# A change to a kernel

A Trainium2 kernel in Tile. Each change is traced through the code before it is run; then its result is given, and at the end why.

## The inputs

From the reference program:

~~~python
D_MODEL = 1024
BATCH = 1
SEQ = 512
DEPTH = 1
CHUNK = 128
RET_HEADS = 4
RET_DK = 128
RET_DV = 256
RET_QK_W = RET_HEADS * RET_DK
RET_V_W = RET_HEADS * RET_DV
SGU_GROUPS = 4
SGU_W = 1024
SGU_GW = SGU_W // SGU_GROUPS
D_FF = 2816
CONV_W = 3
ROPE_BASE = 10000.0
EPS = 1e-6
IN_SPLITS = (RET_QK_W, RET_QK_W, RET_V_W, RET_V_W, SGU_W, SGU_W, D_MODEL, D_MODEL)
IN_W = sum(IN_SPLITS)
kernel_name = "hybrid_retention_sgu_convffn_block"
_drawn_inputs = setup_inputs
def setup_inputs(seed: int = 0) -> dict:
    key = jax.random.key(seed)
    ks = jax.random.split(key, 20)
    f32 = jnp.float32
    nrm = lambda k, shape, s: jax.random.normal(k, shape, f32) * s
    gamma0 = 1.0 - 2.0 ** (-5.0 - np.arange(RET_HEADS, dtype=np.float32))
    logit0 = jnp.asarray(np.log(gamma0) - np.log1p(-gamma0), f32)
    return {
        "x": nrm(ks[0], (BATCH, SEQ, D_MODEL), 1.0),
        "g_pre_mix": 1.0 + nrm(ks[1], (D_MODEL,), 0.05),
        "w_in": nrm(ks[2], (D_MODEL, IN_W), D_MODEL ** -0.5),
        "ret_decay_logit": logit0[None, :] + nrm(ks[3], (2, RET_HEADS), 0.1),
        "sgu_ln_g": 1.0 + nrm(ks[4], (SGU_W,), 0.05),
        "sgu_ln_b": nrm(ks[5], (SGU_W,), 0.02),
        "w_spatial": nrm(ks[6], (SGU_GROUPS, CHUNK, CHUNK), CHUNK ** -0.5),
        "b_spatial": nrm(ks[7], (SGU_GROUPS, CHUNK), 0.02),
        "w_ret_o": nrm(ks[8], (RET_V_W, D_MODEL), RET_V_W ** -0.5),
        "w_sgu_o": nrm(ks[9], (SGU_W, D_MODEL), SGU_W ** -0.5),
        "w_out": nrm(ks[10], (D_MODEL, D_MODEL), D_MODEL ** -0.5),
        "g_post_mix": 1.0 + nrm(ks[11], (D_MODEL,), 0.05),
        "g_pre_ffn": 1.0 + nrm(ks[12], (D_MODEL,), 0.05),
        "w_up": nrm(ks[13], (D_MODEL, 2 * D_FF), D_MODEL ** -0.5),
        "conv_w": nrm(ks[14], (CONV_W, 2 * D_FF), CONV_W ** -0.5),
        "conv_b": nrm(ks[15], (2 * D_FF,), 0.02),
        "w_down": nrm(ks[16], (D_FF, D_MODEL), D_FF ** -0.5),
        "g_post_ffn": 1.0 + nrm(ks[17], (D_MODEL,), 0.05),
    }
def setup_inputs(seed=0):
    import zlib
    import numpy as np
    out = dict(_drawn_inputs(seed))
    spreads = {}
    factors = {'sgu_ln_b': 4.193, 'b_spatial': 4.633, 'conv_b': 3.396}
    for name, (base, spread) in spreads.items():
        noise = np.random.default_rng([zlib.crc32(name.encode()), seed]).standard_normal(out[name].shape)
        drawn = base * np.exp(spread * noise) if base else spread * noise
        out[name] = __import__('jax').numpy.asarray(drawn.astype(out[name].dtype))
    for name, factor in factors.items():
        out[name] = (out[name] * factor).astype(out[name].dtype)
    return out
~~~

## The kernel

This version passes the check below. Parts that the changes do not touch are left out, as marked.

~~~python
from contextlib import ExitStack, nullcontext
import numpy as np
import concourse.bass as bass
import concourse.tile as tile
from concourse import mybir
from concourse.masks import make_identity
from concourse._compat import with_exitstack
F32 = mybir.dt.float32
F32R = mybir.dt.float32r
AF = mybir.ActivationFunctionType
ALU = mybir.AluOpType
P = 128
D = 1024
S = 512
NT = S // P
KD = D // P
DFF = 2816
NF = DFF // P
H = 4
DK = 128
DV = 256
EPS = 1e-6
NW = 146
U0, GATE0, GATE1 = 32, 40, 72
LOOK = 4
NBLK = 60
WARM = 18
RES_OUT = 6
DOWN0 = NW - NF
DP = 9
WHOLE = NF - 2 * DP
EAGER = 5
WIDE = 7
ADDED = (0, 2)
UP0 = DOWN0 - 2 * NF
EARLY = 4
COUPLES = [(i, i + 1) for i in range(4, 20, 2)]
PRE, LNG, LNB = 0, 8, 16
CW, CB = 24, 24 + 3 * 2 * NF
DEC = CB + 2 * NF
NPAR = DEC + 8
@with_exitstack
def tile_block(ctx: ExitStack, tc, xT, x, wall, par, cs, wsp, bsp, gpost, gpre, gffn, out):
    nc = tc.nc
    sb = ctx.enter_context(tc.tile_pool(name="sb", bufs=1))
    pp = ctx.enter_context(tc.tile_pool(name="pp", bufs=8, space=bass.MemoryType.PSUM))
    dp_ = ctx.enter_context(tc.tile_pool(name="dp", bufs=1, space=bass.MemoryType.DRAM))
    uid = [0]
    def nm(s):
        uid[0] += 1
        return f"{s}_{uid[0]}"
    def blk(dt=F32, n="blk", shape=(P, S)):
        return sb.tile(list(shape), dt, tag="blk", bufs=NBLK, name=nm(n))
    def two(dt=F32R, n="two"):
        return sb.tile([P, 2 * S], dt, tag="two", bufs=8, name=nm(n))
    def tmp(n="tmp", shape=(P, S)):
        return sb.tile(list(shape), F32, tag="tmp", bufs=6, name=nm(n))
    def halves(n):
        return [blk(n=n), blk(n=n)]
    def small(n, w, bufs=2):
        return sb.tile([P, w], F32, tag=n, bufs=bufs, name=nm(n))
    def ps(shape=(P, S)):
        return pp.tile(list(shape), F32, tag="ps", name=nm("ps"))
    def const(n, shape):
        return sb.tile(list(shape), F32, tag=n, bufs=1, name=n)
    def copy(o, i):
        nc.scalar.activation(out=o, in_=i, func=AF.Copy)
    def as32(t):
        return t.bitcast(F32)
    def split(hi, lo, src):
        copy(hi, src)
        return nc.vector.tensor_sub(lo, src, as32(hi))
    RES1 = NW - 22 - 44
    RES0 = RES1 - RES_OUT
    FORMS = ("B11", "B21", "T1", "T2", "T3", "T4", "B22")
    units = []
    i = 0
    while i < NW:
# ... lines 79 to 82 left out
        elif GATE0 <= i < GATE1:
            units += pair[:4] + [("blk", i + 2)] + pair[4:] + [("blk", i + 3)]
            i += 4
        elif i == UP0 + 2 * COUPLES[0][0]:
            for a, b in COUPLES:
                pair = [(f, UP0 + 2 * a) for f in FORMS]
                units += pair[:4] + [("blk", UP0 + 2 * b)] + pair[4:] + [("blk", UP0 + 2 * b + 1)]
            i = UP0 + 2 * COUPLES[-1][1] + 2
        elif i == DOWN0:
            for _ in range(2):
# ... lines 93 to 97 left out
        else:
            units.append(("blk", i))
            i += 1
    w_ready, w_pos, w_held, w_raw, w_low, w_behind = {}, [0, 0], [0], {}, {}, []
    def raw_tile():
        return sb.tile([P, 1024], F32, tag="raw", bufs=4, name=nm("raw"))
    def slot(n, at=0, w=1024):
        return sb.tile([P, 1088], F32R, tag="w4", bufs=9, name=nm(n))[:, at : at + w]
    def w_block(i):
        raw = raw_tile() if i else raw0
        resident = RES0 <= i < RES1
        if i > 0:
            nc.sync.dma_start(raw, wall[i])
        if resident:
            hi, lo = [], []
            for c in range(2):
                h_, l_ = blk(F32R, "wh"), blk(F32R, "wl")
                split(h_, l_, raw[:, c * S : (c + 1) * S])
                hi.append(h_)
                lo.append(l_)
        else:
            at = 48 if i >= DOWN0 else 16 if UP0 <= i < UP0 + EARLY else 0
            hi, lo = slot("wh", at), slot("wl", at)
            if i == 0:
                pieces = [slice(0, P), slice(P, S), slice(S, 2 * S)]
                for f in pieces:
                    if f.start:
                        nc.sync.dma_start(raw[:, f], wall[i, :, f])
                    (nc.vector.tensor_copy if f.start == 0 else copy)(hi[:, f], raw[:, f])
                for f in pieces:
                    nc.vector.tensor_sub(lo[:, f], raw[:, f], as32(hi[:, f]))
            else:
                split(hi, lo, raw)
        return hi, lo
    def w_form(form, i):
        if form == "B11":
# ... lines 134 to 144 left out
        elif form == "T4":
            nc.gpsimd.tensor_tensor(out=w_raw["T4"], in0=w_raw["T2"], in1=w_raw["B21"], op=ALU.add)
        w = slot("wf", 0, 1088)
        head = form in FORMS[:4]
        at = S + 16 if (i == GATE0 if head else i == U0) or U0 < i < GATE0 else S + 48
        hi, lo = w[:, at : at + S], w[:, 16 : S + 16]
        split(hi, lo, w_raw[form])
        return hi, lo
    def w_down(form, i):
        if form == "q":
# ... lines 155 to 167 left out
        w = 768 if form == "q" else 1024
        hi, lo = slot("dh", 16 if i == DOWN0 else 48, w), slot("dl", 48, w)
        if w_behind:
            copy(hi, raw)
            with tc.issue_after(w_behind[0]):
                nc.vector.tensor_sub(lo, raw, as32(hi))
        else:
            w_low[form, i] = split(hi, lo, raw).ins
        return hi, lo
    def w_unit(u):
        return w_block(u[1]) if u[0] == "blk" else (w_down if u[0] in "qt" else w_form)(*u)
    def w_size(u):
        return 2 if u[0] in ("blk", "q", "t") else 1
    def w_next():
        u = units[w_pos[1]]
        w_ready[w_pos[1]] = w_unit(u)
        w_pos[1] += 1
        return w_size(u)
    def w_get(look=LOOK, most=99):
        i = w_pos[0]
        w_pos[0] += 1
        room = 2 * look + (2 if w_size(units[i]) == 2 else 0)
        n = sum(w_size(u) for u in units[i : w_pos[1]])
        while w_pos[1] < len(units) and (w_pos[1] <= i or n + w_size(units[w_pos[1]]) <= min(most, max(room, 9 if look == LOOK else 0))):
            n += w_next()
        return w_ready.pop(i)
    def mm3(o, ah, al, bh, bl, start, stop):
        nc.tensor.matmul(o, ah, bh, start=start, stop=False)
        nc.tensor.matmul(o, ah, bl, start=False, stop=False)
        nc.tensor.matmul(o, al, bh, start=False, stop=stop)
    part = const("part", [P, NPAR + 16])[:, :NPAR]
    nc.scalar.dma_start(part, par)
    raw0 = raw_tile()
    nc.scalar.dma_start(raw0[:, 0:P], wall[0, :, 0:P])
    wact = const("wact", [P, 16])
    warm = blk(n="warm", shape=(P, P))
    nc.vector.memset(warm, 0.0)
    w16 = warm.bitcast(mybir.dt.bfloat16)
    copy(wact, warm[:, 0:16])
    def col(i):
        return part[:, i : i + 1]
    xh, xl, xp2, xg = [], [], [], {}
    def load_x(k):
        t = tmp("xT")
        nc.sync.dma_start(t, xT[k])
        if k % 2 == 0:
            xp2.append((two(n="xh"), two(n="xl")))
        h_, l_ = (a[:, k % 2 * S : (k % 2 + 1) * S] for a in xp2[-1])
        nc.scalar.activation(out=h_, in_=t, func=AF.Copy, scale=col(PRE + k))
        xh.append(h_)
        xl.append(l_)
        return t
    def x_low(k, t):
        nc.vector.scalar_tensor_tensor(
            out=xl[k], in0=t, scalar=col(PRE + k), in1=as32(xh[k]), op0=ALU.mult, op1=ALU.subtract
        )
    def x_scaled(k, t):
        xg[k] = blk(n="xg")
        nc.scalar.activation(out=xg[k], in_=t, func=AF.Copy, scale=col(PRE + k))
    hold = raw_tile()
    nc.vector.memset(hold[:, 0:16], 0.0)
    qk = [ps() for _ in range(8)]
    for _ in range(WARM):
        nc.tensor.matmul(qk[7][:, 0 : 2 * P], w16[:, 0:P], w16, start=True, stop=True)
    xts = []
    for k in range(KD):
        xt = load_x(k)
        xts.append(xt)
        if k:
            x_low(k, xt)
        if k == 2:
            copy(hold[:, 0:16], as32(xl[1])[:, 0:16])
        wh, wl = w_get(1 if k < 4 else LOOK)
        if k == 0:
            x_low(k, xt)
            for half in range(2):
                for a, b in ((wh, xh), (wl, xh), (wh, xl)):
                    for m in range(4 * half, 4 * half + 4):
                        nc.tensor.matmul(
                            qk[m], a[:, m * P : (m + 1) * P], b[0], start=a is wh and b is xh, stop=False
                        )
            continue
        if k > 1 and (k - 2) % 4 < 2:
            x_scaled(k - 2, xts[k - 2])
        for m in range(8):
            c = slice(m * P, (m + 1) * P)
            mm3(qk[m], wh[:, c], wl[:, c], xh[k], xl[k], False, k == KD - 1)
    T0, T1 = slice(0, 256), slice(256, 512)
    forms = {n: [] for n in ("S1", "S2", "S3", "S4")}
    def x_forms(k, a=None, b=None, forms=forms):
        a, b = a or xg[k], b or xg[k + 4]
        s_ = blk(n="xs")
        nc.vector.tensor_sub(s_[:, T0], a[:, T1], b[:, T1])
        nc.vector.tensor_sub(s_[:, T1], s_[:, T0], a[:, T0])
        nc.vector.tensor_sub(a[:, T0], a[:, T0], a[:, T1])
        nc.vector.tensor_add(a[:, T1], b[:, T0], s_[:, T1])
        for names, s_ in (("S1", "S2"), s_), (("S3", "S4"), a):
            h_, l_ = blk(F32R, "sh"), blk(F32R, "sl")
            split(h_, l_, s_)
            for n, t in zip(names, (T0, T1)):
                forms[n].append((h_[:, t], l_[:, t]))
    ident = const("ident", [P, P])
    make_identity(nc, ident)
    ones = const("ones", [P, P])
    nc.gpsimd.memset(ones, 1.0)
    wst = blk(n="wst")
    nhalf = const("nhalf", [P, 16])
    nc.gpsimd.memset(nhalf, -0.5)
    def rsqrt(o, v, scale, w):
        t = small("rs", 16, 4)
        nc.gpsimd.tensor_scalar(
            out=t[:, :w], in0=v, scalar1=scale, scalar2=EPS, op0=ALU.mult, op1=ALU.add
        )
        nc.gpsimd.tensor_tensor(out=o, in0=t[:, :w], in1=nhalf[:, :w], op=ALU.pow)
    ss = const("ss", [P, 16])
    for t in range(NT):
        for n in range(2):
            xt = blk(n="x0")
            nc.sync.dma_start(xt, x[t, :, n * S : (n + 1) * S])
            nc.scalar.activation(
                out=xt, in_=xt, func=AF.Square, accum_out=ss[:, 4 * n + t : 4 * n + t + 1]
            )
    nc.vector.tensor_add(ss[:, :NT], ss[:, :NT], ss[:, NT : 2 * NT])
    rstd = const("rstd", [P, NT])
    rsqrt(rstd, ss[:, :NT], 1.0 / D, NT)
    for k in range(2):
        x_forms(k)
    lgt = part[:, DEC : DEC + 8]
    la, lb, lc, lg = (const(n, [P, 8]) for n in ("la", "lb", "lc", "lg"))
    v = nc.vector
    v.tensor_scalar(out=la, in0=lgt, scalar1=-1.0, scalar2=None, op0=ALU.mult)
    v.tensor_tensor(out=la, in0=la, in1=lgt, op=ALU.min)
    nc.scalar.activation(out=la, in_=la, func=AF.Exp)
    v.tensor_scalar(out=lb, in0=la, scalar1=2.0, scalar2=None, op0=ALU.add)
    v.reciprocal(out=lb, in_=lb)
    v.tensor_mul(la, la, lb)
    v.tensor_mul(lb, la, la)
    v.tensor_scalar(out=lc, in0=lb, scalar1=1.0 / 21, scalar2=None, op0=ALU.mult)
    for c in range(19, 1, -2):
        v.scalar_tensor_tensor(
            out=lc, in0=lc, scalar=1.0 / c, in1=lb, op0=ALU.add, op1=ALU.mult
        )
    v.scalar_tensor_tensor(out=lc, in0=lc, scalar=1.0, in1=la, op0=ALU.add, op1=ALU.mult)
    v.tensor_scalar(out=lg, in0=lgt, scalar1=0.0, scalar2=None, op0=ALU.min)
    v.scalar_tensor_tensor(
        out=lg, in0=lc, scalar=-2.0, in1=lg, op0=ALU.mult, op1=ALU.add
    )
    v.tensor_scalar(out=lg[:, 4:8], in0=lg[:, 4:8], scalar1=-1.0, scalar2=None, op0=ALU.mult)
    raw = []
    for m in range(8):
        t = blk(n="qkraw")
        if m % 2:
            nc.vector.tensor_copy(t, qk[m])
        else:
            copy(t, qk[m])
        raw.append(t)
    rb = ps()
    for t in range(NT):
        nc.tensor.matmul(
            rb[:, t * P : (t + 1) * P],
            rstd[:, t : t + 1].to_broadcast([P, P]),
            ident,
            start=True,
            stop=True,
        )
    rbc = blk(n="rbc")
# ... lines 334 to 340 left out
    def iota(o, pattern, base, mult):
        nc.gpsimd.iota(
            o, pattern=pattern, base=base, channel_multiplier=mult,
            allow_small_or_imprecise_dtypes=True,
        )
    (dp, dn), (xp, xn) = halves("dd"), halves("xx")
    def clip(o, i, op):
        v.tensor_scalar(out=o, in0=i, scalar1=0.0, scalar2=None, op0=op)
    iota(dp.rearrange("p (i n) -> p i n", i=2), [[-P, 2], [1, 256]], 0, -1)
    clip(dn, dp, ALU.min)
    clip(dp, dp, ALU.max)
    iota(xp, [[1, S]], -255, 0)
    iota(xn, [[1, S]], -256, 0)
    clip(xp, xp, ALU.max)
    clip(xn, xn, ALU.min)
    ze = const("ze", [P, NT])
    iota(ze[:, 0:2], [[-P, 2]], 255, -1)
    iota(ze[:, 2:4], [[-P, 2]], 0, -1)
    zt = const("zt", [P, H, NT])
    for h in range(H):
        v.tensor_scalar(out=zt[:, h, 0:2], in0=ze[:, 0:2], scalar1=lg[:, h : h + 1], scalar2=None, op0=ALU.mult)
        v.tensor_scalar(out=zt[:, h, 2:4], in0=ze[:, 2:4], scalar1=lg[:, 4 + h : 5 + h], scalar2=None, op0=ALU.mult)
    nc.scalar.activation(out=zt, in_=zt, func=AF.Exp)
    v.tensor_scalar(out=zt, in0=zt, scalar1=DK ** -0.5, scalar2=None, op0=ALU.mult)
    def powers(o, p, n, h):
        v.tensor_scalar(out=o, in0=p, scalar1=lg[:, h : h + 1], scalar2=None, op0=ALU.mult)
        v.scalar_tensor_tensor(
            out=o, in0=n, scalar=lg[:, 4 + h : 5 + h], in1=o, op0=ALU.mult, op1=ALU.add
        )
        nc.scalar.activation(out=o, in_=o, func=AF.Exp)
        return o
    def rotary(m):
        a, b = blk(n="rot"), tmp("rb")
        v.tensor_mul(a, raw[m], cosr)
        v.tensor_mul(b[0:64], raw[m][64:128], sinr[64:128])
        v.tensor_mul(b[64:128], raw[m][0:64], sinr[0:64])
        v.tensor_add(a, a, b)
        return a
    def parts(src, n):
        h_, l_ = blk(F32R, n), blk(F32R, n)
        split(h_, l_, src)
        return h_, l_
    hd = {}
    def prep(h):
        k = rotary(4 + h)
        kp = parts(k, "k")
        q = rotary(h)
        qp = parts(q, "q")
        xi = powers(tmp("xi"), xp, xn, h)
        v.tensor_mul(q, q, xi)
        hd[h] = [qp, kp, parts(q, "qx"), k]
    def k_rows(h):
        k = hd[h][3]
        p = ps()
        for t in range(NT):
            nc.tensor.transpose(p[:, t * P : (t + 1) * P], k[:, t * P : (t + 1) * P], ident)
        kt = tmp("kt")
        v.tensor_mul(
            kt.rearrange("p (t d) -> p t d", t=NT),
            p.rearrange("p (t d) -> p t d", t=NT),
            zt[:, h, :, None].to_broadcast([P, NT, P]),
        )
        hd[h][3] = parts(kt, "kz")
    def t_group():
        acc = [ps() for _ in range(NT)]
        for kp in range(4):
            wh, wl = w_get()
            for t in range(NT):
                c = slice(t * P, (t + 1) * P)
                for kk in range(2):
                    k = 2 * kp + kk
                    f = slice(kk * S, (kk + 1) * S)
                    nc.tensor.matmul(acc[t], xh[k][:, c], wh[:, f], start=k == 0, stop=False)
                    nc.tensor.matmul(acc[t], xh[k][:, c], wl[:, f], start=False, stop=False)
                    nc.tensor.matmul(acc[t], xl[k][:, c], wh[:, f], start=False, stop=k == KD - 1)
            yield acc
    vh, vl = {}, {}
    def v_evac(acc, nh):
        for t in range(NT):
            h_, l_ = blk(F32R, "vh"), blk(F32R, "vl")
            nc.scalar.activation(out=h_, in_=acc[t], func=AF.Copy, scale=rstd[:, t : t + 1])
            v.scalar_tensor_tensor(
                out=l_, in0=acc[t], scalar=rstd[:, t : t + 1], in1=as32(h_),
                op0=ALU.mult, op1=ALU.subtract,
            )
            vh[t, nh], vl[t, nh] = h_, l_
# ... lines 427 to 430 left out
    o_sb = {}
    mv = const("mv", [P, NT, H, 2])
    orstd = const("orstd", [P, H, NT])
    def scores(h):
        (qh, ql), (kh, kl) = hd[h][:2]
        dec = powers(tmp("dec"), dp, dn, h)
        sm = []
        for c in range(2):
            s = ps()
            n = slice(c * 256, (c + 1) * 256)
            for i in range(2):
                m = slice((2 * c + i) * P, (2 * c + i + 1) * P)
                mm3(s[:, i * 256 : (i + 1) * 256], kh[:, m], kl[:, m], qh[:, n], ql[:, n], True, True)
            m = tmp("sm")
            v.scalar_tensor_tensor(
                out=m, in0=s, scalar=DK ** -0.5, in1=dec, op0=ALU.mult, op1=ALU.mult
            )
            sm.append(parts(m, "sm"))
        return sm
    def states(h):
        nh, e = h // 2, slice((h % 2) * DV, (h % 2 + 1) * DV)
        kh, kl = hd[h][3]
        s = ps()
        for d in range(2):
            for i in range(2):
                t = 2 * d + i
                c = slice(t * P, (t + 1) * P)
                mm3(s[:, d * DV : (d + 1) * DV], kh[:, c], kl[:, c], vh[t, nh][:, e], vl[t, nh][:, e],
                    i == 0, i == 1)
        return parts(s, "st")
    def values(h, sm, st):
        nh, e = h // 2, slice((h % 2) * DV, (h % 2 + 1) * DV)
        xh_, xl_ = hd[h][2]
# ... lines 464 to 492 left out
    svz = {}
    sst = const("sst", [P, NT, 2, 6])
    smv = const("smv", [P, NT, 2])
    srstd = const("srstd", [P, NT])
    def sv_evac(acc, nh):
        for t in range(NT):
            z = blk(n="sv")
            nc.scalar.activation(
                out=z, in_=acc[t], func=AF.Gelu_apprx_tanh, scale=rstd[:, t : t + 1]
            )
            v.bn_stats(out=sst[:, t, nh, :], in_=z)
            svz[t, nh] = z
        if nh == 1:
            for t in range(NT):
                v.bn_aggr(out=smv[:, t, :], in_=sst[:, t].rearrange("p a b -> p (a b)"))
            rsqrt(srstd, smv[:, :, 1], 1.0, NT)
    def sv_norm():
        for t in range(NT):
            for q in range(2):
                z = svz[t, q]
                v.tensor_scalar(
                    out=z, in0=z, scalar1=smv[:, t, 0:1], scalar2=srstd[:, t : t + 1],
                    op0=ALU.subtract, op1=ALU.mult,
                )
    ogh, ogl = [], []
    def transposed(src, hi, lo):
        for f in range(4):
            p = ps()
            for t in range(NT):
                nc.tensor.transpose(p[:, t * P : (t + 1) * P], src[t][:, f * P : (f + 1) * P], ident)
            h_, l_ = blk(F32R, "gh"), blk(F32R, "gl")
            split(h_, l_, p)
            hi.append(h_)
            lo.append(l_)
    def g_evac(acc, nh):
        for t in range(NT):
            g = tmp("g")
            nc.scalar.activation(out=g, in_=acc[t], func=AF.Silu, scale=rstd[:, t : t + 1])
            v.tensor_mul(o_sb[t, nh], o_sb[t, nh], g)
    def g_turn(nh):
        transposed([o_sb[t, nh] for t in range(NT)], ogh, ogl)
    for h in range(H):
        gen = t_group()
        k_rows(h)
        sm = scores(h)
        acc = next(gen)
        st = states(h)
        next(gen)
        if h + 1 < H:
            prep(h + 1)
        values(h, sm, st)
        for _ in gen:
            pass
        (v_evac, sv_evac, sv_evac, g_evac)[h](acc, (1, 0, 1, 0)[h])
    for n, acc in enumerate(t_group()):
        if n == 0:
            g_turn(0)
# ... lines 550 to 557 left out
    def f_block(ah, al, n, between=None):
        wh, wl = w_get()
        o = ps()
        for k in range(n):
            if between and k == n // 2:
                between()
            c = slice(k * P, (k + 1) * P)
            mm3(o, wh[:, c], wl[:, c], ah[k], al[k], k == 0, k == n - 1)
        return o
    def x_act(k, t):
        return xh[k][:, t], xl[k][:, t]
    class Pair:
        def __init__(self, func, alloc, act=x_act, forms=forms, scale=None):
            self.func, self.t, self.scale = func, [alloc(), alloc()], scale
            self.act, self.forms = act, forms
            self.b = [ps() for _ in range(3)]
        def product(self, b, act, first, w=None):
            wh, wl = w or w_get()
            o = self.b[b][:, T0]
            for k in range(4):
                c = slice(k * P, (k + 1) * P)
                h_, l_ = act(k)
                for n, (w_, a_) in enumerate(((wh, h_), (wh, l_), (wl, h_))):
                    nc.tensor.matmul(
                        o, w_[:, c], a_, start=first and k == n == 0, stop=k == 3 and n == 2,
                        skip_group_check=True,
                    )
            return o
        def x(self, first, t):
            return lambda k: self.act(first + k, t)
        def s(self, n):
            return lambda k: self.forms[n][k]
        def part1(self):
            c0, c1 = self.t
            o = self.product(0, self.x(0, T0), True)
            copy(c0[:, T0], o)
            o = self.product(1, self.x(4, T0), True)
            v.tensor_add(c0[:, T0], o, c0[:, T0])
            self.product(2, self.s("S1"), True)
            o = self.product(0, self.s("S2"), False)
            copy(c1[:, T0], o)
            if self.scale is not None:
                v.tensor_mul(c0[:, T0], c0[:, T0], self.scale[:, T0])
        def part2(self):
            c0, c1 = self.t
            o = self.product(0, self.s("S3"), False)
            copy(c1[:, T1], o)
            v.tensor_sub(c1[:, T1], self.b[2][:, T0], c1[:, T1])
            self.w = w_get(), w_get()
        def part3(self):
            c0, c1 = self.t
            o = self.product(0, self.x(4, T1), False, self.w[0])
            if self.scale is None:
                copy(c0[:, T1], o)
            else:
                v.tensor_mul(c0[:, T1], o, self.scale[:, T1])
                nc.scalar.activation(out=c0, in_=c0, func=self.func)
            o = self.product(2, self.s("S4"), False, self.w[1])
            v.tensor_sub(c1[:, T0], o, c1[:, T0])
            if self.scale is not None:
                v.tensor_mul(c1, c1, self.scale)
                nc.scalar.activation(out=c1, in_=c1, func=self.func)
    nc.sync.dma_start(wst, wsp)
    bst = blk(n="bst")
    nc.gpsimd.dma_start(bst, bsp.rearrange("g p -> (g p)")[None, :].to_broadcast([P, S]))
    rws = blk(n="rws")
    def row_sums():
        rw = ps()
        nc.tensor.matmul(rw, ones, wst, start=True, stop=True)
        copy(rws, rw)
    uT, late = [], None
    for j in range(KD // 2):
        p = Pair(AF.Gelu_apprx_tanh, lambda: blk(n="u"), scale=rbc)
        p.part1()
        if late:
            late.part3()
        else:
            g_turn(1)
            row_sums()
        p.part2()
        late = p
        uT += p.t
    yh, yl = [], []
    def mix(j):
        gs = slice((j // 2) * P, (j // 2 + 1) * P)
        add = tmp("add", (P, P))
        v.scalar_tensor_tensor(
            out=add, in0=rws[:, gs], scalar=col(LNB + j), in1=bst[:, gs],
            op0=ALU.mult, op1=ALU.add,
        )
        o = ps()
        for t in range(NT):
            nc.tensor.matmul(
                o[:, t * P : (t + 1) * P],
                svz[t, j // 4][:, (j % 4) * P : (j % 4 + 1) * P],
                wst[:, gs],
                start=True,
                stop=True,
            )
        m = tmp("mix")
        v.scalar_tensor_tensor(
            out=m.rearrange("p (t q) -> p t q", t=NT),
            in0=o.rearrange("p (t q) -> p t q", t=NT),
            scalar=col(LNG + j),
            in1=add[:, None, :].to_broadcast([P, NT, P]),
            op0=ALU.mult,
            op1=ALU.add,
        )
        v.tensor_mul(uT[j], m, uT[j])
        h_, l_ = blk(F32R, "yh"), blk(F32R, "yl")
        split(h_, l_, uT[j])
        yh.append(h_)
        yl.append(l_)
    def gated_pair(ah, al, late=None):
        p = Pair(AF.Sigmoid, lambda: tmp("sig"), scale=rbc)
        p.part1()
        if late:
            late.part3()
        o = [f_block(ah, al, KD)]
        p.part2()
        o.append(f_block(ah, al, KD, p.part3))
        return zip(o, p.t)
    r = []
    for j in range(KD // 2):
        for o, t in gated_pair(ogh, ogl, late if j == 0 else None):
            b = blk(n="r")
            v.tensor_mul(b, o, t)
            r.append(b)
        mix(2 * j)
        mix(2 * j + 1)
    mh, ml = [], []
    for j in range(KD // 2):
        for i, (o, t) in enumerate(gated_pair(yh, yl)):
            v.tensor_mul(t, o, t)
            nc.gpsimd.tensor_tensor(out=t, in0=t, in1=r[2 * j + i], op=ALU.add)
            h_, l_ = blk(F32R, "mh"), blk(F32R, "ml")
            split(h_, l_, t)
            mh.append(h_)
            ml.append(l_)
    def bcast(src, n):
        t = halves(n)
        for i in range(2):
            nc.gpsimd.dma_start(t[i], src[None, i * S : (i + 1) * S].to_broadcast([P, S]))
        return t
    class Down:
        def __init__(self, ah, al, nk, res):
            self.a, self.nk, self.res = (ah, al), nk, res
            self.acc = [[ps(), ps()] for _ in range(NT)]
            for k in range(nk - res):
                wh, wl = w_get()
                for t in range(NT):
                    for n in range(2):
                        f = slice(n * S, (n + 1) * S)
                        self.mms(t, k, n, wh[:, f], wl[:, f])
            self.held = [w_get() for _ in range(res)]
        def mms(self, t, k, n, bh, bl):
            c = slice(t * P, (t + 1) * P)
            ah, al = self.a[0][k][:, c], self.a[1][k][:, c]
            o = self.acc[t][n]
            nc.tensor.matmul(o, ah, bh, start=k == 0, stop=False)
            nc.tensor.matmul(o, ah, bl, start=False, stop=False)
            nc.tensor.matmul(o, al, bh, start=False, stop=k == self.nk - 1)
        def finish(self, t, n):
            for i, (wh, wl) in enumerate(self.held):
                self.mms(t, self.nk - self.res + i, n, wh[n], wl[n])
            return self.acc[t][n]
    def mean_square(q, i, p):
        j = tmp("junk")[:, : p.shape[-1]]
        nc.scalar.activation(out=j, in_=p, func=AF.Square, scale=D ** -0.5, accum_out=q[:, i : i + 1])
    def row_scale(q):
        s_, o = small("qs", 1, 4), small("qr", 1, 4)
        i = v.scalar_tensor_tensor(
            out=s_, in0=q[:, 0:1], scalar=EPS, in1=q[:, 1:2], op0=ALU.add, op1=ALU.add
        )
        nc.gpsimd.tensor_tensor(out=o, in0=s_, in1=nhalf[:, 0:1], op=ALU.pow)
        return o, i
    gpm, gpf = bcast(gpost, "gpm"), bcast(gpre, "gpr")
    h2h, h2l = ([two(n=n).rearrange("p (i s) -> p i s", i=2) for _ in range(4)] for n in ("h2h", "h2l"))
    h2r = [[blk(n="h2r") for _ in range(4)] for _ in range(2)]
    x1 = [[dp_.tile([P, S], F32, tag=f"x1_{t}{n}", name=f"x1_{t}{n}") for n in range(2)] for t in range(NT)]
    def norms(t, acc):
        xt = halves("x1")
        for n in range(2):
            nc.sync.dma_start(xt[n], x[t, :, n * S : (n + 1) * S])
        q = small("q", 2, 4)
        for n in range(2):
            mean_square(q, n, acc[n])
        sc, _ = row_scale(q)
        q = small("q", 2, 4)
        for n in range(2):
            z = tmp("z")
            v.scalar_tensor_tensor(
                out=z, in0=acc[n], scalar=sc, in1=gpm[n], op0=ALU.mult, op1=ALU.mult
            )
            v.tensor_add(xt[n], xt[n], z)
            mean_square(q, n, xt[n])
            nc.gpsimd.dma_start(x1[t][n], xt[n])
            if n == 0 and t in ADDED:
                nc.gpsimd.dma_start(out[t, :, 0:S], xt[0])
        return xt, q
    def scaled(xt, q):
        sc, _ = row_scale(q)
        zs = []
        for n in range(2):
            z = tmp("xn")
            v.scalar_tensor_tensor(
                out=z, in0=xt[n], scalar=sc, in1=gpf[n], op0=ALU.mult, op1=ALU.mult
            )
            zs.append(z)
        return zs
    def turn(t, zs):
        g, c = t // 2, slice((t % 2) * P, (t % 2 + 1) * P)
        raws = []
        for n in range(2):
            p = ps()
            for f in range(4):
                nc.tensor.transpose(p[:, f * P : (f + 1) * P], zs[n][:, f * P : (f + 1) * P], ident)
            for i in range(2):
                hi, lo = (h[2 * n + i][:, :, t * P : (t + 1) * P] for h in (h2h, h2l))
                raw = h2r[g][2 * n + i].rearrange("p (i n) -> p i n", i=2)[:, :, c]
                pf = p[:, 2 * i * P : 2 * (i + 1) * P].rearrange("p (i n) -> p i n", i=2)
                copy(hi, pf)
                low = v.tensor_sub(lo, pf, as32(hi))
                raws.append((raw, pf))
        for raw, pf in raws:
            copy(raw, pf)
        return low
    def h2(k, t):
        return tuple(h[k // 2][:, k % 2, t] for h in (h2h, h2l))
    h2forms = {n: [None] * 4 for n in ("S1", "S2", "S3", "S4")}
    def h2_parts(n, i, src):
        h_, l_ = blk(F32R, "sh"), blk(F32R, "sl")
        split(h_, l_, src)
        for j in range(2):
            f = slice(j * 256, (j + 1) * 256)
            h2forms[n][2 * i + j] = h_[:, f], l_[:, f]
    def h2_sums(i):
        a0, b0, a1, b1 = h2r[0][i], h2r[0][i + 2], h2r[1][i], h2r[1][i + 2]
        v.tensor_sub(b1, a1, b1)
        v.tensor_sub(a1, a0, a1)
        v.tensor_sub(a0, b1, a0)
        v.tensor_add(b0, b0, a0)
        for n, t in zip(("S1", "S2", "S3", "S4"), (b1, a0, a1, b0)):
            h2_parts(n, i, t)
    def h2_block(w, o, q, between=None):
        wh, wl = w
        for k in range(KD):
            if between and k == KD // 2:
                between()
            c = slice(k * P, (k + 1) * P)
            mm3(o[:, q], wh[:, c], wl[:, c], *h2(k, q), k == 0, k == KD - 1)
    def up_block(between=None):
        (wh, wl), o = w_get(), ps()
        for k in range(KD):
            if between and k == KD // 2:
                between()
            c = slice(k * P, (k + 1) * P)
            mm3(o, wh[:, c], wl[:, c], *h2(k, slice(0, S)), k == 0, k == KD - 1)
        return o
    early_w, early_o = [], []
    def early(e, q, between=None):
        if q == 0:
            early_w.append(w_get(1))
            early_o.append(ps())
        h2_block(early_w[e], early_o[e], (T0, T1)[q], between)
    dn_ = Down(mh, ml, KD, RES_OUT)
    zs = {}
    for t in range(NT):
        acc = [dn_.finish(t, 0)]
        if t > 1:
            low = turn(t - 2, zs[t - 2])
        if t == 3:
            with tc.issue_after(low.ins):
                zs[2] = scaled(*xq)
        acc.append(dn_.finish(t, 1))
        xq = norms(t, acc)
        if t != 2:
# ... lines 835 to 839 left out
    for e in range(EARLY):
        early(e, 1)
    gp, dforms = [], []
    def conv(o, m):
        c = tmp("cv")
        nc.scalar.activation(
            out=c, in_=o, func=AF.Identity, scale=col(CW + 3 * m + 1), bias=col(CB + m)
        )
        v.scalar_tensor_tensor(
            out=c[:, 1:S], in0=o[:, 0 : S - 1], scalar=col(CW + 3 * m), in1=c[:, 1:S],
            op0=ALU.mult, op1=ALU.add,
        )
        v.scalar_tensor_tensor(
            out=c[:, 0 : S - 1], in0=o[:, 1:S], scalar=col(CW + 3 * m + 2), in1=c[:, 0 : S - 1],
            op0=ALU.mult, op1=ALU.add,
        )
        return c
    def gated(ca, cb):
        nc.scalar.activation(out=ca, in_=ca, func=AF.Gelu_apprx_tanh)
        gp.append(blk(n="gp"))
        v.tensor_mul(gp[-1], ca, cb)
    def two_parts(t, wide=False):
        if wide:
            w = two(n="fw")
            h_, l_ = w[:, :S], w[:, S:]
        else:
            h_, l_ = blk(F32R, "fh"), blk(F32R, "fl")
        split(h_, l_, t)
        return h_, l_
    def down_forms(j):
        a, b = gp[2 * j], gp[2 * j + 1]
        first = blk(F32R, "fa")
        split(first[:, T0], first[:, T1], a[:, T0])
# ... lines 873 to 879 left out
        th, tl = two_parts(a, j >= WIDE)
        dforms.append({
            "A11": (first[:, T0], first[:, T1]), "A12": (bh[:, T0], bl[:, T0]), "A22": (bh[:, T1], bl[:, T1]),
            "S1": (sh[:, T0], sl[:, T0]), "S2": (sh[:, T1], sl[:, T1]),
            "S3": (th[:, T0], tl[:, T0]), "S4": (th[:, T1], tl[:, T1]),
        })
    def tile_done(i, o):
        gated(*(conv(t, 2 * i + s_) for s_, t in enumerate(o)))
        if i < COUPLES[-1][1]:
            if i in (7, 11, 13, 17):
                down_forms(len(dforms))
        elif len(dforms) < EAGER:
            down_forms(len(dforms))
    couples = dict(COUPLES)
    i = 0
    while i < NF:
        if i in couples:
            p = Pair(None, lambda: tmp("c"), h2, h2forms)
            p.part1()
            o = [up_block()]
            p.part2()
            o.append(up_block(p.part3))
            tile_done(i, p.t)
            tile_done(i + 1, o)
            i += 2
        else:
            o = []
            for e in (2 * i, 2 * i + 1):
                o.append(early_o[e] if e < EARLY else up_block())
            if i < 2:
                h2_sums(i)
# ... lines 911 to 913 left out
    UNITS = (("q", 0, "A11"), ("q", 2, "A12"), ("q", 1, "S4"), ("t", 0, "S1"), ("t", 2, "S2"), ("t", 1, "S3"), ("t", 3, "A22"))
    M1, M2, M3, M5, M6, M7, M4, M8 = range(8)
    whole = []
    def products(m, j, steps={}, one=False):
        for n, (unit, at, act) in enumerate(UNITS):
            if n in (0, 3):
                wh, wl = w_get(most=9 if one and j == DP - 1 else 99)
            if j == 0 and n not in m:
                m[n] = ps()
            f = slice(at * 256, (at + 1) * 256)
            ah, al = dforms[j][act]
            for t in range(2):
                c = slice(t * P, (t + 1) * P)
                o = m[n][:, t * 256 : (t + 1) * 256]
                for i, (a_, w_) in enumerate(((ah, wh), (ah, wl), (al, wh))):
                    nc.tensor.matmul(
                        o, a_[:, c], w_[:, f], start=j == t == i == 0,
                        stop=j == DP - 1 and i == 2 and n not in (M2, M3, M4), skip_group_check=True,
                    )
            steps.get(n, lambda: None)()
    def add_whole(m, t, g, w, last=False, banks=(0, 1)):
        wh, wl = w
        c = slice(t * P, (t + 1) * P)
        for n in banks:
            b = ((M2, M3), (M4, M8))[t // 2][n]
            o = m[b][:, (t % 2) * 256 : (t % 2 + 1) * 256]
            for k in range(2):
                f = slice(k * S + n * 256, k * S + (n + 1) * 256)
                ah, al = whole[2 * g + k]
                for i, (a_, w_) in enumerate(((ah, wh), (ah, wl), (al, wh))):
                    nc.tensor.matmul(
                        o, a_[:, c], w_[:, f], start=b == M8 and t == 2 and g == k == i == 0,
                        stop=last and k == 1 and i == 2, skip_group_check=True,
                    )
    m = {}
    m[M8] = ps()
    later = (("w", 0), ("w", 1), ("f", 5), ("w", 2), ("f", 6), ("w", 3), ("f", 7), ("f", 8))
    c11, c12, c21, c22 = c4 = [blk(n="c") for _ in range(4)]
    e1, e3, uu, yy = tmp("e1"), tmp("e3"), tmp("uu"), tmp("yy")
    def after7():
        v.tensor_add(e1, m[M7], uu)
        v.tensor_sub(yy, m[M5], e1)
        w_behind.append(v.tensor_sub(c12, m[M5], uu).ins)
    def after4(yy=yy):
        v.tensor_add(c21, m1[M4], e0)
        v.tensor_add(c12, c12, e3)
        v.tensor_add(c22, c22, yy)
    steps = {
        M1: lambda: copy(e1, m[M1]),
        M2: lambda: v.tensor_add(c11, m[M2], e1),
        M3: lambda: copy(e3, m[M3]),
        M6: lambda: v.tensor_add(uu, m[M6], e1), M7: after7,
    }
    for j in range(DP):
        products(m, j, steps if j == DP - 1 else {}, True)
        if j + 1 < DP:
            with tc.issue_after(w_low["t", DOWN0 + j + 1]):
                for kind, i in {0: later[:1], 1: later[1:3], 2: later[3:4], 3: later[4:6], 4: later[6:7], 5: later[7:]}.get(j, ()):
                    if kind == "w":
                        whole.append(two_parts(gp[2 * DP + i], i > 1))
                    else:
                        down_forms(i)
        if j in (3, 5):
            w = w_get()
            for t in range(NT):
                add_whole(m, t, j // 2 - 1, w, j == 5)
            if j == 5:
                copy(c22, m[M8])
    gpf = bcast(gffn, "gpf")
    qn = [small("q", 4, 4) for _ in range(NT)]
    zg = []
    def first_share(t):
        zg.append(blk(n="zg"))
        for i in range(2):
            src = c4[2 * (t // 2) + i][:, (t % 2) * 256 : (t % 2 + 1) * 256]
            j = tmp("junk")
            nc.scalar.activation(out=j[:, :256], in_=src, func=AF.Square, scale=D ** -0.5, accum_out=qn[t][:, 2 + i : 3 + i])
            v.tensor_mul(zg[t][:, i * 256 : (i + 1) * 256], src, gpf[0][:, i * 256 : (i + 1) * 256])
        v.tensor_add(qn[t][:, 0:1], qn[t][:, 2:3], qn[t][:, 3:4])
    m1, e0 = m, e1
    m = {n: m[o] for n, o in ((M1, M8), (M2, M1), (M3, M2), (M5, M3), (M6, M6), (M7, M5), (M4, M7), (M8, M4))}
    e1, uu, xx, yy = (blk(n="e") for _ in range(4))
    def after6():
        v.tensor_add(uu, m[M6], e1)
        v.tensor_sub(xx, m[M5], uu)
    def after7():
        v.tensor_add(uu, m[M7], uu)
        v.tensor_sub(yy, m[M5], uu)
    steps = {M1: lambda: copy(e1, m[M1]), M6: after6, M7: after7}
    for j in range(DP):
        products(m, j, steps if j == DP - 1 else {})
        if j == 0:
            w_behind.clear()
            after4()
# ... lines 1008 to 1011 left out
    PIECES = [whole_rows, ((0, 256), (256, 512), (512, 1024)), whole_rows, ((0, 512), (512, 768), (768, 1024))]
    def rows(t, sc, z, xt, some=(0, 1, 2)):
        last = t == NT - 1
        for i, (a, b) in enumerate(PIECES[t]):
            if i not in some or a == 0 and t in ADDED:
                continue
            f = slice(a % S, a % S + b - a)
            o = z[a // S][:, f]
            v.scalar_tensor_tensor(
                out=o, in0=o, scalar=sc, in1=xt[a // S][:, f], op0=ALU.mult, op1=ALU.add
            )
            (nc.scalar if last and i == 1 else nc.sync).dma_start(out[t, :, a:b], o)
# ... lines 1024 to 1033 left out
    for t in (0, 2, 1, 3):
        last = t == NT - 1
        xt = xs[t]
        if last:
            for n in range(2):
# ... lines 1039 to 1043 left out
        z, zs_ = blk(n="z"), blk(n="zs")
        for i, (b, e) in enumerate((((M2, e1), (M3, xx)), ((M4, uu), (M8, yy)))[t // 2]):
            f, h = slice((t % 2) * 256, (t % 2 + 1) * 256), slice(i * 256, (i + 1) * 256)
            v.tensor_add(z[:, h], m[b][:, f], e[:, f])
# ... lines 1048 to 1062 left out
        with tc.issue_after(qs.ins):
            if wait:
                rows(*wait, (1, 2) if last else (0, 1))
        wait = (t, sc, (zg[t], zs_), xt)
    rows(*wait)
def _parts(a, n, w):
    k = a.shape[0] // P
    return a.reshape(k, P, n, w).transpose(2, 1, 0, 3).reshape(n, P, k * w)
def _rows(a):
    return a.reshape(a.shape[0] // P, P, a.shape[1])
def _pairs(a):
    return a.reshape(4, 2, P, S).transpose(0, 2, 1, 3).reshape(4, P, 2 * S)
def _inter(a, b):
    return np.stack([a, b], 1).reshape(2 * a.shape[0], *a.shape[1:])
def _two(a):
    b = _parts(a, 8, P).reshape(4, 2, P, 2, S)
    return np.stack([
        np.concatenate([b[:, 0, :, 0], b[:, 1, :, 0]], -1), np.concatenate([b[:, 1, :, 1], b[:, 0, :, 1]], -1),
    ], 1)
def _up(a):
    for i, _ in COUPLES:
        b, c = a[2 * i].reshape(P, 2, S), a[2 * i + 1].reshape(P, 2, S)
        a[2 * i : 2 * i + 2] = np.stack([
            np.concatenate([b[:, 0], c[:, 0]], -1), np.concatenate([c[:, 1], b[:, 1]], -1),
        ])
    return a
def _gates(a, w):
    return np.concatenate([_two(a), _parts(w, 8, P).reshape(4, 2, P, 1024)], 1).reshape(16, P, 1024)
def _quads(a):
    b = a.reshape(DP, 2, P, 2, 256)
    return np.concatenate([b[:, 0, :, 0], b[:, 1, :, 1], b[:, 1, :, 0], b[:, 0, :, 1]], -1)
def _down(a):
    r = 2 * DP * P
    return np.concatenate([
        p for n in range(2) for c in [a[:, n * S : (n + 1) * S]]
        for p in (_quads(c[:r]), c[r:].reshape(WHOLE // 2, 2, P, S).transpose(0, 2, 1, 3).reshape(-1, P, 1024))
    ])
def _cols(a):
    return np.ascontiguousarray(a.reshape(-1, P).T)
def _rope():
    half = DK // 2
    inv = (1.0 / (np.float32(10000.0) ** (np.arange(half, dtype=np.float32) / np.float32(half)))).astype(np.float32)
    ang = (np.arange(S, dtype=np.float32)[None, :] * inv[:, None]).astype(np.float32).astype(np.float64)
    c, s = np.cos(ang), np.sin(ang)
    return np.stack([np.concatenate([c, c]), np.concatenate([s, -s])]).astype(np.float32)
def kernel(**inputs):
# ... lines 1109 to 1130 left out
    par = np.concatenate([
        _cols(i["g_pre_mix"]), _cols(i["sgu_ln_g"]), _cols(i["sgu_ln_b"]), cw, cb,
        np.broadcast_to(i["ret_decay_logit"].reshape(1, 8), (P, 8)),
    ], 1)
# ... lines 1135 to 1148 left out
    args = [
        nc.dram_tensor(n, a.shape, mybir.dt.from_np(a.dtype), kind="ExternalInput").ap()
        for n, a in arrays.items()
    ]
    o = nc.dram_tensor("out", (NT, P, D), F32, kind="ExternalOutput").ap()
# ... lines 1154 to 1158 left out
~~~

## The check

Each version is built for the chip and then run in the instruction-level simulator with its race detector on. The run must end, and the outputs must be finite and agree with the reference within bounds. A version can fail by a data race, a semaphore race, a deadlock, NaN or inf, wrong values, a read of memory that it has not written, or a refusal by the build. The simulator fills memory that was never written with NaN and refuses most reads of bytes that still belong to an earlier tile. Tile gives a tile its slot at its first write; tiles of one tag take their slots in the order in which the code first writes them, while other ready work may be reordered; a deadlock over slots is found when the kernel is built.

## Change 1, to the kernel above

~~~diff
--- before.py
+++ after.py
@@ -23,7 +23,8 @@
 NW = 146
 U0, GATE0, GATE1 = 32, 40, 72
 LOOK = 4
-NBLK = 60
+NBLK = 48
+NODD = 6
 WARM = 18
 RES_OUT = 6
 DOWN0 = NW - NF
@@ -51,6 +52,8 @@
         return f"{s}_{uid[0]}"
     def blk(dt=F32, n="blk", shape=(P, S)):
         return sb.tile(list(shape), dt, tag="blk", bufs=NBLK, name=nm(n))
+    def odd(low, dt=F32, n="odd", shape=(P, S)):
+        return sb.tile(list(shape), dt, tag="odd" + "hl"[low], bufs=NODD, name=nm(n))
     def two(dt=F32R, n="two"):
         return sb.tile([P, 2 * S], dt, tag="two", bufs=8, name=nm(n))
     def tmp(n="tmp", shape=(P, S)):
@@ -199,8 +202,10 @@
     nc.scalar.dma_start(part, par)
     raw0 = raw_tile()
     nc.scalar.dma_start(raw0[:, 0:P], wall[0, :, 0:P])
-    wact = const("wact", [P, 16])
-    warm = blk(n="warm", shape=(P, P))
+    warm = odd(False, n="warm", shape=(P, P))
+    wact, nhalf = const("wact", [P, 16]), const("nhalf", [P, 16])
+    odd(True, n="none")
+    ss, zt, la, lb = const("ss", [P, 16]), const("zt", [P, H, NT]), const("la", [P, 8]), const("lb", [P, 8])
     nc.vector.memset(warm, 0.0)
     w16 = warm.bitcast(mybir.dt.bfloat16)
     copy(wact, warm[:, 0:16])
@@ -271,7 +276,6 @@
     ones = const("ones", [P, P])
     nc.gpsimd.memset(ones, 1.0)
     wst = blk(n="wst")
-    nhalf = const("nhalf", [P, 16])
     nc.gpsimd.memset(nhalf, -0.5)
     def rsqrt(o, v, scale, w):
         t = small("rs", 16, 4)
@@ -279,10 +283,9 @@
             out=t[:, :w], in0=v, scalar1=scale, scalar2=EPS, op0=ALU.mult, op1=ALU.add
         )
         nc.gpsimd.tensor_tensor(out=o, in0=t[:, :w], in1=nhalf[:, :w], op=ALU.pow)
-    ss = const("ss", [P, 16])
     for t in range(NT):
         for n in range(2):
-            xt = blk(n="x0")
+            xt = odd(n, n="x0")
             nc.sync.dma_start(xt, x[t, :, n * S : (n + 1) * S])
             nc.scalar.activation(
                 out=xt, in_=xt, func=AF.Square, accum_out=ss[:, 4 * n + t : 4 * n + t + 1]
@@ -293,7 +296,7 @@
     for k in range(2):
         x_forms(k)
     lgt = part[:, DEC : DEC + 8]
-    la, lb, lc, lg = (const(n, [P, 8]) for n in ("la", "lb", "lc", "lg"))
+    lc, lg = const("lc", [P, 8]), const("lg", [P, 8])
     v = nc.vector
     v.tensor_scalar(out=la, in0=lgt, scalar1=-1.0, scalar2=None, op0=ALU.mult)
     v.tensor_tensor(out=la, in0=la, in1=lgt, op=ALU.min)
@@ -356,7 +359,6 @@
     ze = const("ze", [P, NT])
     iota(ze[:, 0:2], [[-P, 2]], 255, -1)
     iota(ze[:, 2:4], [[-P, 2]], 0, -1)
-    zt = const("zt", [P, H, NT])
     for h in range(H):
         v.tensor_scalar(out=zt[:, h, 0:2], in0=ze[:, 0:2], scalar1=lg[:, h : h + 1], scalar2=None, op0=ALU.mult)
         v.tensor_scalar(out=zt[:, h, 2:4], in0=ze[:, 2:4], scalar1=lg[:, 4 + h : 5 + h], scalar2=None, op0=ALU.mult)
@@ -377,7 +379,8 @@
         v.tensor_add(a, a, b)
         return a
     def parts(src, n):
-        h_, l_ = blk(F32R, n), blk(F32R, n)
+        still = n in ("k", "kz", "sm", "qx")
+        h_, l_ = (odd(low, F32R, n) if still else blk(F32R, n) for low in (False, True))
         split(h_, l_, src)
         return h_, l_
     hd = {}
@@ -533,8 +536,8 @@
         transposed([o_sb[t, nh] for t in range(NT)], ogh, ogl)
     for h in range(H):
         gen = t_group()
+        sm = scores(h)
         k_rows(h)
-        sm = scores(h)
         acc = next(gen)
         st = states(h)
         next(gen)
@@ -618,9 +621,9 @@
                 v.tensor_mul(c1, c1, self.scale)
                 nc.scalar.activation(out=c1, in_=c1, func=self.func)
     nc.sync.dma_start(wst, wsp)
-    bst = blk(n="bst")
+    bst = odd(False, n="bst")
     nc.gpsimd.dma_start(bst, bsp.rearrange("g p -> (g p)")[None, :].to_broadcast([P, S]))
-    rws = blk(n="rws")
+    rws = odd(True, n="rws")
     def row_sums():
         rw = ps()
         nc.tensor.matmul(rw, ones, wst, start=True, stop=True)
@@ -680,7 +683,7 @@
     r = []
     for j in range(KD // 2):
         for o, t in gated_pair(ogh, ogl, late if j == 0 else None):
-            b = blk(n="r")
+            b = odd(len(r) % 2, n="r")
             v.tensor_mul(b, o, t)
             r.append(b)
         mix(2 * j)
@@ -733,7 +736,7 @@
         return o, i
     gpm, gpf = bcast(gpost, "gpm"), bcast(gpre, "gpr")
     h2h, h2l = ([two(n=n).rearrange("p (i s) -> p i s", i=2) for _ in range(4)] for n in ("h2h", "h2l"))
-    h2r = [[blk(n="h2r") for _ in range(4)] for _ in range(2)]
+    h2r = [[odd(k, n="h2r") for _ in range(4)] for k in range(2)]
     x1 = [[dp_.tile([P, S], F32, tag=f"x1_{t}{n}", name=f"x1_{t}{n}") for n in range(2)] for t in range(NT)]
     def norms(t, acc):
         xt = halves("x1")
@@ -856,7 +859,8 @@
         return c
     def gated(ca, cb):
         nc.scalar.activation(out=ca, in_=ca, func=AF.Gelu_apprx_tanh)
-        gp.append(blk(n="gp"))
+        late = len(gp) >= NF - 8
+        gp.append(odd(len(gp) % 2, n="gp") if late else blk(n="gp"))
         v.tensor_mul(gp[-1], ca, cb)
     def two_parts(t, wide=False):
         if wide:
@@ -948,7 +952,7 @@
     m = {}
     m[M8] = ps()
     later = (("w", 0), ("w", 1), ("f", 5), ("w", 2), ("f", 6), ("w", 3), ("f", 7), ("f", 8))
-    c11, c12, c21, c22 = c4 = [blk(n="c") for _ in range(4)]
+    c11, c12, c21, c22 = c4 = [odd(n % 2, n="c") for n in range(4)]
     e1, e3, uu, yy = tmp("e1"), tmp("e3"), tmp("uu"), tmp("yy")
     def after7():
         v.tensor_add(e1, m[M7], uu)
@@ -983,7 +987,7 @@
     qn = [small("q", 4, 4) for _ in range(NT)]
     zg = []
     def first_share(t):
-        zg.append(blk(n="zg"))
+        zg.append(odd(t % 2, n="zg"))
         for i in range(2):
             src = c4[2 * (t // 2) + i][:, (t % 2) * 256 : (t % 2 + 1) * 256]
             j = tmp("junk")
@@ -992,7 +996,7 @@
         v.tensor_add(qn[t][:, 0:1], qn[t][:, 2:3], qn[t][:, 3:4])
     m1, e0 = m, e1
     m = {n: m[o] for n, o in ((M1, M8), (M2, M1), (M3, M2), (M5, M3), (M6, M6), (M7, M5), (M4, M7), (M8, M4))}
-    e1, uu, xx, yy = (blk(n="e") for _ in range(4))
+    e1, uu, xx, yy = (odd(n % 2, n="e") for n in range(4))
     def after6():
         v.tensor_add(uu, m[M6], e1)
         v.tensor_sub(xx, m[M5], uu)
~~~

### Trace

1. Hunks in order.
 - `NBLK` goes from 60 to 48; `NODD = 6` is new.
 - `odd()` adds tags "oddh" and "oddl", six [P,512] slots each.
 - `warm` moves to oddh. `nhalf`, `ss`, `zt`, `la`, `lb` are declared earlier. `odd(True, n="none")` is a call with no use.
 - `x0` goes to odd by `n`.
 - `parts` sends "k", "kz", "sm", "qx" to odd.
 - `scores(h)` now precedes `k_rows(h)`.
 - `bst` and `rws`, `r`, `h2r`, the last eight `gp`, `c4`, `zg` and the second pass's `e1, uu, xx, yy` go to odd.
 - "blk" keeps everything else, at 48 slots.

2. Space. Before, 60 slots of 512 fp32 are 60 x 2048 bytes. After, 48 + 6 + 6 = 60 slots of the same size. The moved constants keep their shapes, so the footprint does not grow.

3. Early tiles. Is the unwritten "none" tile a slot leak? A slot is given at a first write, and this tile has none, so it takes nothing. `nhalf` is still filled by `nc.gpsimd.memset(nhalf, -0.5)` before `rsqrt`. `ss` gets its eight columns from the `accum_out` writes; the tensor_add reads 0:8 only. `zt` is written in the h loop for columns 0:2 and 2:4, then Exp. `la` and `lb` are written before they are read. All closed by those lines.

4. Odd slots in retention. Per head, the first-write order of the hi parts is k, qx, sm, sm, kz. At `prep(h+1)` the live ones are qx(h), sm0, sm1, k(h+1), qx(h+1): five, as kz(h) ends in `states(h)` and k(h) in `scores(h)`. The lo tag is the same. Five fit six. The swap of `scores` and `k_rows` is data-neutral: scores reads `hd[h][:2]`, and k_rows rewrites only entry 3, which states reads afterwards.

5. Odd slots later. `bst` plus four of the eight `r` is five in oddh; `rws` plus four `r` is five in oddl. `h2r` puts four in each tag, first written in `turn`, after every `r` has been read by the `mh` loop. The late `gp` (14 to 21) put four in each. `c4` adds two per tag, giving six. At the end `c4` two, `zg` two and e/uu/xx/yy two make six per tag, with `gp` finished. The odd tags hold.

6. Now "blk" at 48, around the mixer output. `mh` and `ml` take 16, six resident weight blocks take 6 x 4 = 24, `gpm` and `gpf` take 4, and `norms` takes 2 for `xt`. That is 46, since `h2r` has left. It fits.

7. "blk" in the up projection. `h2_sums(0)` and `(1)` each make four pairs: 16 tiles, live to the last couple (18, 19). At tile 17, three forms exist. Each form makes `first`, bh, bl, sh, sl, th, tl: seven tiles, provided that bh, bl, sh and sl come from blk; their allocation lies in the left-out lines of `down_forms`. Then 21 + 16 + `gp[6..13]` 8 = 45, and the fourth form leaves 50. Does that lock? The blocked writes want slots that couple (18, 19) frees, and its matmuls need no new blk tile, so they may be scheduled ahead. Step 7 alone decides nothing.

8. "blk" in the down projection. How long do the forms live? The first pass runs `for j in range(DP): products(m, j, ..., True)` and reads `dforms[j][act]`. The second pass runs `for j in range(DP): products(m, j, ...)` and reads the same `dforms[j]` for the other output half. So form 0 is released only after second-pass j = 0, and the first pass's j = 8 needs form 8 written. All nine forms must coexist.

9. Count them. `first` is printed as blk: 9 tiles. `th, tl = two_parts(a, j >= WIDE)` with WIDE = 7 gives blk pairs for j = 0..6: 14 tiles. bh, bl, sh, sl over nine forms are 36 tile widths, allocated in unseen lines. The tag "two" has eight slots. th/tl of forms 7 and 8 take two of them, and `two_parts(gp[2 * DP + i], i > 1)` takes two for whole 2 and 3. At most four wide slots remain, worth eight widths, so 28 of the 36 fall to blk. Whole 0 and 1 are not wide: 4 tiles, first used at j = 3. Without whole, 9 + 14 + 28 = 51; with it, 55.

10. Does that agree with the passing code? There `c4` adds three before the second pass for 58, inside 60; `c21`, `gpf` and `zg` can wait for releases in the second pass. The old limit fits the count closely. In the new version `c4` is gone from blk, yet 55, or 51 if `whole` could be released early, is still above 48. The tmp tag has six slots of its own, which a blk tile cannot take, so it cannot absorb the difference.

11. Can reordering rescue it as in step 7? A blk tile of a late form waits for a slot held by an earlier form. That slot is freed only by second-pass matmuls. The second pass takes its accumulators by `m = {n: m[o] ...}` from the first pass's own PSUM tiles: its M2 bank is the old M1, whose accumulation at j = 8 has to finish and be read by `copy(e1, m[M1])` first. Those j = 8 matmuls read form 8. So form 8 waits for a slot, the slot waits for the second pass, and the second pass waits for form 8. The late `gp` in odd relieve nothing, since the forms themselves stay in blk.

12. Ranking. The odd tags, the moved constants and the swapped calls close. The blk shortfall is met while the build assigns slots, on every schedule, before any value is computed. The uncertainty is the unseen allocation of bh, bl, sh and sl, bounded in step 9. The forecast is a slot deadlock in the down projection.

Verdict before the run: it deadlocks (chance of passing: 12 in 100).

### Result

The version deadlocked.

~~~text
DeadlockException: Deadlock detected!
Tile fl_1259_7401 (needed by I-7403, InstTensorTensor from kernel.py::75) is waiting for a slot of tag 'blk' of pool 'sb' (bufs=48); all of that tag's slots are held by fa_1050_6187, fa_1087_6417, fa_1153_6857, fa_1190_7078, fa_1252_7384, fa_984_5747, fh_1052_6195, fh_1054_6199, fh_1056_6203, fh_1089_6425, fh_1091_6429, fh_1093_6433, fh_1155_6865, fh_1157_6869, fh_1159_6873, fh_1192_7086, fh_1194_7090, fh_1196_7094, fh_1242_7320, fh_1250_7380, fh_1254_7392, fh_1256_7396, fh_1258_7400, fh_986_5755, fh_988_5759, fh_990_5763, fl_1053_6196, fl_1055_6200, fl_1057_6204, fl_1090_6426, fl_1092_6430, f [cut]
Tile dl_1298_7672 (needed by I-7674, InstTensorTensor from kernel.py::75) is waiting for a slot of tag 'w4' of pool 'sb' (bufs=9); all of that tag's slots are held by dh_1271_7489, dh_1283_7544, dh_1289_7622, dh_1297_7671, dl_1272_7490, dl_1284_7545, dl_1290_7623, wh_1286_7598, wl_1287_7599.
Tile raw_1313_7821 (needed by I-7822, InstTensorTensor from kernel.py::165) is waiting for a slot of tag 'raw' of pool 'sb' (bufs=4); all of that tag's slots are held by raw_1296_7667, raw_1299_7693, raw_1307_7740, raw_1310_7797.
If the tiles on a line above must be live at the same time, raise bufs= for their tag or give some of them another tag.
  line 1158, in kernel: with tile.TileContext(nc) as tc:
~~~

## Trying a fix

Steps 9 and 11 found it: 55 tiles against bufs=48. The message's `fl_1259_7401` likely ends form 5: `fa_1252_7384` is the sixth `fa`, and `fh_1242_7320`, `fh_1250_7380` fit whole 0 and 1. The holder list is cut. A repair must move seven tiles out of "blk".

~~~diff
--- before.py
+++ after.py
@@ -873,5 +873,5 @@
     def down_forms(j):
         a, b = gp[2 * j], gp[2 * j + 1]
-        first = blk(F32R, "fa")
+        first = blk(F32R, "fa") if j == EAGER - 1 else odd(j % 2, F32R, "fa")
         split(first[:, T0], first[:, T1], a[:, T0])
         s_ = blk(n="fs")
~~~

Eight `first` tiles leave "blk": 47 remain, with a likely peak of exactly 48 while form 6 is made. Each odd tag holds two early `first` plus four late `gp`, later four `first` plus two `c4`: six. Form 4 stays in "blk" because `gp[20]` still needs a slot. `zg` and `e1` wait for A11 reads of the second pass, which need neither. Space is unchanged. The zero slack and the left-out lines are the risk. Chance of passing: 80 in 100.

The patched version passed the check.

The pass confirms that moving eight `first` tiles cures the fault for the check; the patched version was not run on a chip. It gives up spare slots in the odd tags while the forms are made: both can fill to six there too. "A repair must move seven tiles" is too strong: joining the tags again into one "blk" of 60 slots would also give the forms room, though it takes back the split. Seven more "blk" slots taken from the odd tags would leave those tags five in all, too few for the tiles counted in steps 4 and 5. The wide tiles of forms 7 and 8 and the peak of 48 rest on left-out lines, and the pass shows only that the slots sufficed.

## Why change 1 failed

Slots are counted per tag, and tiles of one tag that live at the same time need one each; the message says as much. Both `products` loops read every `dforms[j]`, so the forms already made cannot leave before the second pass, and that pass comes after the form whose low part is waiting.

Before the change one tag of 60 served forms, `whole`, `gp` and `c4` together, so a slot that one group left free could serve another.

On a chip. The build stops while the instructions are being ordered, so no program exists and nothing reaches a chip.

The trace in hindsight. Steps 8 to 11 decided it: two passes read every form, so "blk" cannot turn over.

Step 11 is false in "The late `gp` in odd relieve nothing": at form 5 six pending tiles (`gp[14]` to `gp[17]`, `gp[20]`, `gp[21]`) are kept out of "blk", though 48 is still too few. Its "form 8 waits for a slot" misplaces the stop: form 5 already lacks its last tile, written after first-pass j = 1.

Step 9's 55 rested on left-out lines of `down_forms`; the names and numbers in the cut list fit seven "blk" tiles per form for 0 to 4, but say nothing of the wide tiles of forms 7 and 8. The count also leaves out `gp`. Step 7's open doubt is settled: form 3 was placed, as form 4's `fa` tile among the holders shows.

To carry over. When a pool tag is split into smaller tags with the same total, recount the live tiles of each tag at every build-up, including half-finished groups and sources still pending. Check whether the last reader of a held tile comes after the tile that is waiting.
